# A change to a kernel

A Trainium2 kernel in Tile. Each change is traced through the code before it is run; then its result is given, and at the end why.

## The inputs

From the reference program:

~~~python
D_MODEL = 1024
BATCH = 1
SEQ = 256
DEPTH = 2
HG_HEADS = 8
HG_DK = 128
HG_DV = 128
HG_WIDTH = HG_HEADS * HG_DK
HG_CHUNK = 64
ATT_Q_HEADS = 16
ATT_KV_HEADS = 4
ATT_GROUP = ATT_Q_HEADS // ATT_KV_HEADS
ATT_HEAD_DIM = 64
ATT_WIDTH = ATT_Q_HEADS * ATT_HEAD_DIM
ATT_KV_WIDTH = ATT_KV_HEADS * ATT_HEAD_DIM
WINDOW = 128
ATT_BLOCK = 128
ROPE_THETA = 500000.0
ROPE_DIM = ATT_HEAD_DIM // 4
FFN_HIDDEN = ((8 * D_MODEL // 3 + 255) // 256) * 256
EPS = 1e-6
MIN_F = 1e-30
IN_SIZES = (HG_WIDTH, HG_WIDTH, HG_WIDTH, HG_WIDTH, ATT_WIDTH, ATT_KV_WIDTH, ATT_KV_WIDTH, D_MODEL, D_MODEL)
IN_COLS = 4 * HG_WIDTH + ATT_WIDTH + 2 * ATT_KV_WIDTH + 2 * D_MODEL
kernel_name = "hgrn2_swa_sink_gated_hybrid"
_drawn_inputs = setup_inputs
def setup_inputs(seed: int = 0) -> dict:
    key = jax.random.key(seed)
    ks = jax.random.split(key, 16)
    f32 = jnp.float32
    nrm = lambda k, shape, scale: jax.random.normal(k, shape, f32) * scale
    return {
        "x": nrm(ks[0], (BATCH, SEQ, D_MODEL), 1.0),
        "norm1": 1.0 + nrm(ks[1], (DEPTH, D_MODEL), 0.01),
        "w_in": nrm(ks[2], (DEPTH, D_MODEL, IN_COLS), D_MODEL ** -0.5),
        "lb_logits": nrm(ks[3], (DEPTH, HG_WIDTH), 0.5),
        "hg_norm": 1.0 + nrm(ks[4], (DEPTH, HG_WIDTH), 0.01),
        "attn_sinks": nrm(ks[5], (DEPTH, ATT_Q_HEADS), 0.5),
        "w_pa": nrm(ks[6], (DEPTH, HG_WIDTH, D_MODEL), HG_WIDTH ** -0.5),
        "w_pb": nrm(ks[7], (DEPTH, ATT_WIDTH, D_MODEL), ATT_WIDTH ** -0.5),
        "w_o": nrm(ks[8], (DEPTH, D_MODEL, D_MODEL), D_MODEL ** -0.5),
        "norm2": 1.0 + nrm(ks[9], (DEPTH, D_MODEL), 0.01),
        "w_gate": nrm(ks[10], (DEPTH, D_MODEL, FFN_HIDDEN), D_MODEL ** -0.5),
        "w_up": nrm(ks[11], (DEPTH, D_MODEL, FFN_HIDDEN), D_MODEL ** -0.5),
        "w_down": nrm(ks[12], (DEPTH, FFN_HIDDEN, D_MODEL), FFN_HIDDEN ** -0.5),
        "final_norm": 1.0 + nrm(ks[13], (D_MODEL,), 0.01),
    }
def setup_inputs(seed=0):
    import zlib
    import numpy as np
    out = dict(_drawn_inputs(seed))
    spreads = {}
    factors = {'norm1': 7.145,
     'lb_logits': 3.563,
     'hg_norm': 8.0,
     'attn_sinks': 6.415,
     'norm2': 5.518,
     'final_norm': 5.487}
    for name, (base, spread) in spreads.items():
        noise = np.random.default_rng([zlib.crc32(name.encode()), seed]).standard_normal(out[name].shape)
        drawn = base * np.exp(spread * noise) if base else spread * noise
        out[name] = __import__('jax').numpy.asarray(drawn.astype(out[name].dtype))
    for name, factor in factors.items():
        out[name] = (out[name] * factor).astype(out[name].dtype)
    return out
~~~

## The kernel

This version passes the check below.

~~~python
from contextlib import ExitStack
import concourse.bass as bass
import concourse.tile as tile
from concourse import mybir
from concourse._compat import with_exitstack
F32 = mybir.dt.float32
F32R = mybir.dt.float32r
BF16 = mybir.dt.bfloat16
U8 = mybir.dt.uint8
AF = mybir.ActivationFunctionType
ALU = mybir.AluOpType
AX = mybir.AxisListType
P = 128
D = 1024
S = 256
NT = S // P
DEPTH = 2
KT = D // P
HEADS = 8
QH = 16
KVH = 4
HD = 64
FFN = 2816
FB = FFN // P
EPS = 1e-6
MIN_F = 1e-30
NRAW, NW = 3, 5
YA, YB, YC, YS, YO, YP, YD, YE, YQ = 4, 3, 4, 2, 2, 2, 3, 2, 5
NEG = -1e30
C_HQ, C_HF, C_HI, C_HG, C_AQ, C_AK, C_GA, C_GB = 0, 1024, 2048, 3072, 4096, 5120, 5632, 6656
C_MASK, C_COS, C_SIN, C_DIAG, C_LEV = 0, 256, 288, 320, 352
C_COLS = C_LEV + 128
@with_exitstack
def trunk(ctx, tc, x, norm1, w_in, lb_logits, hg_norm, attn_sinks, w_pa, w_pb, w_o, norm2,
          w_gate, w_up, w_down, final_norm, const_f, out):
    nc = tc.nc
    pinned, pe_order = [False], [False]
    class Ordered:
        def __init__(self, engine):
            self.engine = engine
            self.always = engine is nc.tensor
        def __getattr__(self, name):
            call = getattr(self.engine, name)
            def issue(*args, **kw):
                ins = call(*args, **kw)
                return tc.keep_in_program_order(ins) if pinned[0] or self.always and pe_order[0] else ins
            return issue
    V, A, G, T = (Ordered(e) for e in (nc.vector, nc.scalar, nc.gpsimd, nc.tensor))
    hp = ctx.enter_context(tc.tile_pool(name="hp", bufs=1))
    hp.tile([P, 224], F32, tag="lead", name="lead")
    hp.tile([P, KT, 2, S], F32R, tag="xx", name="xx_lead")
    st = hp.tile([P, 8, P], F32, tag="st", name="st")
    cp = ctx.enter_context(tc.tile_pool(name="cp", bufs=1))
    rawp = ctx.enter_context(tc.tile_pool(name="rawp", bufs=NRAW))
    wp = ctx.enter_context(tc.tile_pool(name="wp", bufs=NW))
    big = ctx.enter_context(tc.tile_pool(name="big", bufs=6))
    sm = ctx.enter_context(tc.tile_pool(name="sm", bufs=2))
    pp = ctx.enter_context(tc.tile_pool(name="pp", bufs=2, space=bass.MemoryType.PSUM))
    def psum(name, tag="mm"):
        return pp.tile([P, 512], F32, tag=tag, name=name, bufs=4 if tag == "mm" else 2)
    def btile(shape, name, tag="b", dt=F32):
        return big.tile(shape, dt, tag=tag, name=name, bufs=6)
    def ztile(shape, name, tag="z", dt=F32):
        return sm.tile(shape, dt, tag=tag, name=name, bufs={"z": 4, "hx": 4, "rp": 2}[tag])
    xs = [cp.tile([P, D], F32, tag=f"x{t}", name=f"x{t}") for t in range(NT)]
    rows1 = cp.tile([16, P], F32, tag="rows1", name="rows1")
    nc.scalar.dma_start(rows1, norm1.rearrange("l (k p) -> (l k) p", p=P))
    nc.sync.dma_start(xs[0], x[0, 0:P, :])
    rows = cp.tile([96, P], F32, tag="rows", name="rows")
    ones = cp.tile([P, P], F32, tag="ones", name="ones")
    G.memset(ones, 1.0)
    ident = cp.tile([P, P], F32, tag="ident", name="ident")
    G.affine_select(out=ident, in_=ones, pattern=[[-1, P]], compare_op=ALU.is_equal, fill=0.0, base=0,
                    channel_multiplier=1)
    mhalf = cp.tile([P, 16], F32, tag="mhalf", name="mhalf")
    G.memset(mhalf, -0.5)
    first = cp.tile([P, 16], F32, tag="first", name="first")
    A.copy(first[:, 0:1], ones[:, 0:1])
    gps = psum("gps", "at")
    T.transpose(gps[:, :16], rows1, ident[:16, :16])
    g1 = cp.tile([P, DEPTH, KT], F32, tag="g1", name="g1")
    pinned[0] = True
    V.tensor_copy(g1, gps[:, :16].rearrange("p (l k) -> p l k", l=DEPTH))
    gcol = cp.tile([P, 3, 2, DEPTH, KT], F32, tag="gcol", name="gcol")
    g2, ghg, lbl = (gcol[:, i, 0] for i in range(3))
    lb = cp.tile([P, DEPTH, KT], F32, tag="lb", name="lb")
    oml = cp.tile([P, DEPTH, KT], F32, tag="oml", name="oml")
    cf = cp.tile([P, C_COLS], F32, tag="cf", name="cf")
    amask = cf[:, C_MASK:C_MASK + 256]
    nsink = cp.tile([P, DEPTH * QH], F32, tag="nsink", name="nsink")
    cp.tile([P, 16], F32, tag="fill", name="fill")
    cm = cp.tile([P, C_COLS - C_LEV], U8, tag="cm", name="cm")
    def tables():
        gp2 = psum("gp2", "at")
        T.transpose(gp2[:, :96], rows, ident[:96, :96])
        V.tensor_copy(gcol, gp2[:, :96].rearrange("p (a u l k) -> p a u l k", a=3, u=2, l=DEPTH))
        tc.keep_in_program_order(V.tensor_scalar(nsink, nsink, -1.0, None, ALU.mult))
        G.memset(st, 0.0)
        tc.keep_in_program_order(G.tensor_copy(cm, cf[:, C_LEV:C_COLS]))
        e = cp.tile([P, DEPTH, KT], F32, tag="lbe", name="lbe")
        mx = cp.tile([P, 2 * KT], F32, tag="lbm", name="lbm")[:, :KT]
        V.tensor_tensor(mx, lbl[:, 0], lbl[:, 1], ALU.max)
        for i in range(DEPTH):
            V.tensor_tensor(e[:, i], lbl[:, i], mx, ALU.subtract)
        A.activation(e, e, AF.Exp)
        V.tensor_tensor(mx, e[:, 0], e[:, 1], ALU.add)
        V.reciprocal(mx, mx)
        for i in range(DEPTH):
            V.tensor_tensor(e[:, i], e[:, i], mx, ALU.mult)
        V.tensor_tensor(lb[:, 0], e[:, 0], e[:, 0], ALU.subtract)
        V.tensor_tensor(lb[:, 1], e[:, 0], e[:, 1], ALU.add)
        V.tensor_tensor(lb[:, 1], lb[:, 1], e[:, 0], ALU.subtract)
        V.tensor_scalar(oml, lb, -1.0, 1.0, ALU.mult, ALU.add)
    groups = [(4 * i, min(4, FB - 4 * i)) for i in range((FB + 3) // 4)]
    def a_chunk(src, c):
        return [(src, 0, 4, 512 * c, 512), (src, 4, 4, 512 * c, 512)]
    plan = []
    for l in range(DEPTH):
        win = w_in[l]
        for c0 in (C_AK, C_AQ, C_AQ + 512, C_HI, C_HI + 512):
            plan += [(win, 0, 4, c0, 512), (win, 4, 4, c0, 512)]
        for g in range(2):
            for col in (C_HF, C_HQ):
                plan += [(win, 0, KT, col + 512 * g + 256 * b, 256) for b in range(2)]
        for c in range(2):
            plan += [(win, 0, 4, C_HG + 512 * c, 512), (win, 4, 4, C_HG + 512 * c, 512)]
        for c in range(2):
            plan += [(win, 0, 4, C_GB + 512 * c, 512), (win, 4, 4, C_GB + 512 * c, 512)] + a_chunk(w_pb[l], c)
        for c in range(2):
            plan += [(win, 0, 4, C_GA + 512 * c, 512), (win, 4, 4, C_GA + 512 * c, 512)]
        plan += [(w_pa[l], 4 * h, 4, 512 * c, 512) for h in range(2) for c in range(2)]
        plan += a_chunk(w_o[l], 0) + a_chunk(w_o[l], 1)
        for gi, (b0, nb) in enumerate(groups):
            for b in range(nb // 2):
                plan += [(w[l], 0, KT, (b0 + 2 * b) * P, 256) for w in (w_gate, w_up)]
            if gi:
                plan += [(w_down[l], groups[gi - 1][0], 4, 512 * c, 512) for c in range(2)]
        plan.append((w_down[l], groups[-1][0], 2, 0, D))
    raws, ready = [], []
    taken = [0]
    def load(j):
        src, k0, nk, c0, n = plan[j]
        raw = rawp.tile([P, nk, n], F32, tag="raw", name=f"raw{j}")
        step_ = nk // 2 if j < 2 else nk
        for k in range(0, nk, step_):
            nc.sync.dma_start(raw[:, k:k + step_], src[(k0 + k) * P:(k0 + k + step_) * P, c0:c0 + n].rearrange(
                "(k p) c -> p k c", p=P))
        if j == 0:
            nc.sync.dma_start(xs[1], x[0, P:2 * P, :])
        elif j == 1:
            nc.sync.dma_start(cf, const_f)
            G.memset(rows, 0.0)
            for i, vec in enumerate((norm2, hg_norm, lb_logits)):
                nc.scalar.dma_start(rows[32 * i:32 * i + 16, :], vec.rearrange("l (k p) -> (l k) p", p=P))
            nc.scalar.dma_start(nsink, attn_sinks.rearrange("l h -> (l h)").partition_broadcast(P))
        if nk == KT:
            parts = [raw[:, :, i * P:(i + 1) * P] for i in range(n // P)]
        elif n == 512:
            parts = [raw[:, 2 * i:2 * i + 2, :] for i in range(nk // 2)]
        else:
            parts = [raw[:, i:i + 1, :] for i in range(nk)]
        raws.extend(parts)
    loaded = [0]
    def ahead(n):
        while len(ready) < min(n, 2 * len(plan)):
            while loaded[0] < len(plan) and len(raws) < len(ready) + 4:
                load(loaded[0])
                loaded[0] += 1
            i = len(ready)
            shape = list(raws[i].shape)
            hi = wp.tile(shape, F32R, tag="wh", name=f"wh{i}")
            lo = wp.tile(shape, F32R, tag="wl", name=f"wl{i}")
            A.copy(hi, raws[i])
            V.tensor_tensor(lo, raws[i], hi.bitcast(F32), ALU.subtract)
            ready.append((hi, lo))
    def take(n):
        i = taken[0]
        ahead(i + max(n, NW - 1))
        taken[0] += n
        return ready[i:i + n]
    def used():
        done[0] += 1
        ahead(done[0] + NW - 1)
    done = [0]
    def mm3(ps, ah, al, wh, wl, first, last):
        T.matmul(ps, ah, wh, start=first, stop=False)
        T.matmul(ps, ah, wl, start=False, stop=False)
        T.matmul(ps, al, wh, start=False, stop=last)
    def form_a(pss, act, skew=False, ks=range(KT), first=True, last=True):
        ks = list(ks)
        units = take(len(ks) // 2)
        def one(i, t):
            (ah, al), kk = act(ks[i])
            wh, wl = units[i // 2]
            sl = slice(t * P, (t + 1) * P)
            mm3(pss[t], ah[:, kk, sl], al[:, kk, sl], wh[:, i % 2, :], wl[:, i % 2, :],
                first and i == 0, last and i == len(ks) - 1)
        if skew:
            for t in range(NT):
                for i in range(len(ks)):
                    one(i, t)
                    if t == NT - 1 and i % 2 == 1:
                        used()
                    if i % 2 == 1:
                        yield
        else:
            for i in range(len(ks)):
                for t in range(NT):
                    one(i, t)
                if i % 2 == 1:
                    used()
                yield
    def form_b(ps, n, unit, ks=range(KT)):
        wh, wl = unit
        def wide(k):
            T.matmul(ps, wh[:, k, :], n.xx[:, k], start=k == 0, stop=k == KT - 1)
        def narrow(k):
            T.matmul(ps[:, 0:S], wl[:, k, :], n.xx[:, k, 0, :], start=False, stop=False)
        for k0 in ks[::4]:
            for one in (wide, narrow) if k0 == 0 else (narrow, wide):
                for k in range(k0, k0 + 4):
                    one(k)
            yield
    def join(dst, ps):
        A.copy(dst, ps[:, S:])
        V.tensor_tensor(dst, ps[:, 0:S], dst, ALU.add)
    def split(hi, lo, src):
        A.copy(hi, src)
        V.tensor_tensor(lo, src, hi.bitcast(F32), ALU.subtract)
    def split_gain(hi, lo, ps, gain, name):
        tmp = ztile([P, 4, P], name, "rp")
        V.tensor_tensor(tmp, ps.rearrange("p (k c) -> p k c", k=4),
                        gain.rearrange("p (k o) -> p k o", o=1).to_broadcast([P, 4, P]), ALU.mult)
        split(hi, lo, tmp)
    def evac_scaled(dst, ps, r):
        A.activation(dst, ps, AF.Copy, scale=r)
    class Norm:
        def __init__(self, gain, name):
            self.gain, self.name = gain, name
            self.xx = hp.tile([P, KT, 2, S], F32R, tag="xx", name=f"xx_{name}")
            self.xh, self.xl = self.xx[:, :, 0, :], self.xx[:, :, 1, :]
            self.rb = sm.tile([P, 1, S], F32, tag="rb", name=f"rb_{name}", bufs=1)
            self.ss = sm.tile([P, NT, 3], F32, tag="ss", name=f"ss_{name}")
            self.r = [sm.tile([P, 1], F32, tag=f"r{t}", name=f"r_{name}{t}") for t in range(NT)]
        def act(self, k):
            return (self.xh, self.xl), k
        def square(self, t, c, sl=None):
            sl = sl or slice(512 * c, 512 * c + 512)
            junk = ztile([P, 512], f"junk_{self.name}{t}{c}", "rp", BF16)
            A.activation(junk[:, :sl.stop - sl.start], xs[t][:, sl], AF.Square, scale=D ** -0.5,
                         accum_out=self.ss[:, t, c:c + 1])
        def partial(self, t, c):
            V.tensor_scalar(self.ss[:, t, c:c + 1], self.ss[:, t, c:c + 1], self.ss[:, t, 0:1] if c else EPS, None,
                            ALU.add)
        def scale(self, t, last=1):
            r = self.r[t]
            V.tensor_tensor(r, self.ss[:, t, last - 1:last], self.ss[:, t, last:last + 1], ALU.add)
            G.tensor_tensor(r, r, mhalf[:, 0:1], ALU.pow)
        def turn(self, t, c):
            ps = psum(f"xp_{self.name}{t}{c}", "hg")
            for j in range(4):
                k = 4 * c + j
                T.transpose(ps[:, j * P:(j + 1) * P], xs[t][:, k * P:(k + 1) * P], ident)
            sl = slice(t * P, (t + 1) * P)
            ks = slice(4 * c, 4 * c + 4)
            split_gain(self.xh[:, ks, sl], self.xl[:, ks, sl], ps, self.gain[:, ks], f"xg_{self.name}{t}{c}")
        def part(self, t, c):
            self.turn(t, c)
            self.square(t, c)
            if c == 1:
                self.scale(t)
            else:
                self.partial(t, 0)
            yield 1
        def spread(self):
            rp = psum(f"rp_{self.name}", "at")
            for t in range(NT):
                dg = sm.tile([P, P], F32, tag="dg", name=f"dg_{self.name}{t}", bufs=1)
                tc.keep_in_program_order(V.tensor_scalar(dg, ident, self.r[t], None, ALU.mult))
                T.matmul(rp[:, t * P:(t + 1) * P], ones, dg, start=True, stop=True)
            A.copy(self.rb[:, 0, :], rp[:, :S])
        def wide(self):
            return self.rb.to_broadcast([P, 2, S])
    def halves(name, tags="rr"):
        return [tuple(btile([P, 4, S], f"{name}{n}{g}", tags[g], F32R) for n in "hl") for g in range(2)]
    def act_of(hv):
        return lambda k: (hv[k // 4], k % 4)
    sides = []
    def start(gen, wait=0):
        sides.append([gen, wait])
        return sides[-1]
    def step(side):
        try:
            side[1] = next(side[0])
        except StopIteration:
            if side in sides:
                sides.remove(side)
            side[0] = None
    def finish(side):
        while side[0] is not None:
            step(side)
    def run(gen):
        for _ in gen:
            for side in list(sides):
                side[1] -= 1
                if side[1] <= 0:
                    step(side)
    def layer(l, n1):
        act, rs, rb, spread = n1.act, n1.r, n1.wide(), n1.spread
        def proj(name, consume, a=act, skew=False):
            pss = [psum(f"{name}{l}_{t}") for t in range(NT)]
            it = form_a(pss, a, skew)
            if skew:
                for _ in range(KT // 2 - 1):
                    next(it)
                    yield
                next(it)
                consume(0, pss[0])
                yield
                yield from it
                consume(1, pss[1])
            else:
                yield from it
                for t in range(NT):
                    consume(t, pss[t])
        def rope(buf, nh, t):
            v3 = buf.rearrange("p (h d) -> p h d", d=HD)
            co = cf[:, C_COS + 16 * t:C_COS + 16 * t + 16].rearrange("p (o c) -> p o c", o=1)
            si = cf[:, C_SIN + 16 * t:C_SIN + 16 * t + 16].rearrange("p (o c) -> p o c", o=1)
            ta = ztile([P, QH, 16], f"ropa{l}{t}{nh}", "rp")
            tb = ztile([P, QH, 16], f"ropb{l}{t}{nh}", "rp")
            V.tensor_tensor(ta[:, :nh], v3[:, :nh, 0:16], co.to_broadcast([P, nh, 16]), ALU.mult)
            V.tensor_tensor(tb[:, :nh, 0:8], v3[:, :nh, 8:16], si[:, :, 0:8].to_broadcast([P, nh, 8]), ALU.mult)
            V.tensor_tensor(tb[:, :nh, 8:16], v3[:, :nh, 0:8], si[:, :, 8:16].to_broadcast([P, nh, 8]), ALU.mult)
            V.tensor_tensor(v3[:, :nh, 0:16], ta[:, :nh], tb[:, :nh], ALU.add)
        akv = [ztile([P, 512], f"akv{l}{t}", "hx") for t in range(NT)]
        kT = ztile([P, 2, S], f"kT{l}", "hx")
        aq = [btile([P, D], f"aq{l}{t}") for t in range(NT)]
        qT = [btile([P, 4, S], f"qT{l}{g}") for g in range(2)]
        v = [btile([P, D], f"v{l}{t}") for t in range(NT)]
        mix = [btile([P, D], f"mix{l}{t}") for t in range(NT)]
        gate = [btile([P, D], f"gate{l}{t}") for t in range(NT)]
        att = halves(f"att{l}")
        oT = halves(f"o{l}")
        mT = halves(f"m{l}", "rh")
        fqk = [[btile([P, 4, S], f"{n}{l}{g}", "h") for n in "fqk"] for g in range(2)]
        state = {}
        def keys():
            for t in range(NT):
                rope(akv[t][:, 0:256], KVH, t)
            yield 3
            kp = psum(f"kp{l}", "at").rearrange("p (a c) -> p a c", a=2)
            for t in range(NT):
                for a in range(2):
                    T.transpose(kp[:, a, t * P:(t + 1) * P], akv[t][:, a * P:(a + 1) * P], ident)
            A.copy(kT, kp)
        def queries(g):
            for t in range(NT):
                ps = psum(f"qp{l}{t}{g}", "at")
                for i in range(4):
                    T.transpose(ps[:, i * P:(i + 1) * P], aq[t][:, g * 512 + i * P:g * 512 + (i + 1) * P], ident)
                A.copy(qT[g][:, :, t * P:(t + 1) * P], ps.rearrange("p (i c) -> p i c", i=4))
        def attend(n):
            g, i0 = n // 2, 2 * (n % 2)
            s = state["sp"][:, n % 2]
            m = sm.tile([P, 4, 2, 2, 2], F32, tag="stat", name=f"stat{l}{n}", bufs=3)
            for t in range(NT):
                W = (t + 1) * P
                pss = [psum(f"qk{l}{n}{t}{u}", "hg" if t else "at") for u in range(2)]
                for i in range(2):
                    for u in range(2):
                        pr = slice(u * 64, u * 64 + 64)
                        T.matmul(pss[u][:, i * W:(i + 1) * W], qT[g][pr, i0 + i, t * P:(t + 1) * P], kT[pr, g, 0:W],
                                 start=True, stop=True)
                for i in range(2):
                    for u in range(2):
                        V.tensor_tensor_reduce(s[:, 2 * u + i, t * P:t * P + W], pss[u][:, i * W:(i + 1) * W],
                                               amask[:, 256 - W:256], op0=ALU.add, op1=ALU.max, scale=1.0,
                                               scalar=-3.0e38, accum_out=m[:, 0, t, u, i:i + 1])
            nsk = nsink.rearrange("p (l g u h) -> p l g u h", l=DEPTH, g=2, u=2)[:, l, g, :, i0:i0 + 2]
            for t in range(NT):
                V.scalar_tensor_tensor(m[:, 1, t], m[:, 0, t], -0.125, nsk, ALU.mult, ALU.min)
                V.tensor_tensor(m[:, 2, t], m[:, 1, t], nsk, ALU.subtract)
            for t in range(NT):
                for u in range(2):
                    for i in range(2):
                        sv = s[:, 2 * u + i, t * P:t * P + (t + 1) * P]
                        A.activation(sv, sv, AF.Exp, bias=m[:, 1, t, u, i:i + 1], scale=0.125,
                                     accum_out=m[:, 0, t, u, i:i + 1])
            state["exp"] = A.activation(m[:, 2], m[:, 2], AF.Exp).ins
            V.tensor_tensor(m[:, 3], m[:, 0], m[:, 2], ALU.add)
            V.reciprocal(m[:, 3], m[:, 3])
            for t in range(NT):
                for u in range(2):
                    for i in range(2):
                        sv = s[:, 2 * u + i, t * P:t * P + (t + 1) * P]
                        V.tensor_scalar(sv, sv, m[:, 3, t, u, i:i + 1], None, ALU.mult)
        def turn(n):
            s = state["sp"][:, n % 2]
            for u in range(2):
                ps = psum(f"pt{l}{n}{u}", "at")
                for i in range(2):
                    for t in range(NT):
                        T.transpose(ps[:, i * S + t * P:i * S + t * P + P], s[:, 2 * u + i, t * P:t * P + P], ident)
                A.copy(s[:, 2 * u:2 * u + 2, 0:S], ps.rearrange("p (i c) -> p i c", i=2))
            ps = psum(f"pt{l}{n}2", "hg")
            for i in range(4):
                T.transpose(ps[:, i * P:(i + 1) * P], s[:, i, 2 * P:3 * P], ident)
            A.copy(s[:, :, S:3 * P], ps.rearrange("p (i c) -> p i c", i=4))
        def values(n):
            g, pT = n // 2, state["sp"][:, n % 2]
            pos = [psum(f"pv{l}{n}{u}", "at") for u in range(2)]
            for u in range(2):
                vs = slice(256 + (2 * g + u) * HD, 256 + (2 * g + u + 1) * HD)
                for i in range(2):
                    o = pos[u][i * 64:i * 64 + 64, 0:S]
                    T.matmul(o, akv[0][:, vs], pT[:, 2 * u + i, 0:S], start=True, stop=False)
                    T.matmul(o[:, P:S], akv[1][:, vs], pT[:, 2 * u + i, S:3 * P], start=False, stop=True)
            for u in range(2):
                kk = 2 * u + n % 2
                split(att[g][0][:, kk, :], att[g][1][:, kk, :], pos[u][:, :S])
        def attention():
            state["sp"] = sm.tile([P, 2, 4, 384], F32, tag="sp", name=f"sp{l}", bufs=1)
            for t in range(NT):
                rope(aq[t], QH, t)
            yield YQ
            queries(0)
            yield 2
            for n in range(5):
                if n < 4:
                    attend(n)
                yield YA
                if n:
                    turn(n - 1)
                    yield YB
                    values(n - 1)
                if n == 1:
                    queries(1)
                yield YC
        def decays(g):
            f, q, k = fqk[g]
            with tc.issue_after(state["exp"]):
                A.activation(f, f, AF.Sigmoid)
                A.activation(k, q, AF.Sigmoid)
            V.tensor_tensor(q, q, k, ALU.mult)
            for i in range(4):
                h = 4 * g + i
                A.activation(f[:, i, :], f[:, i, :], AF.Identity, bias=lb[:, l, h:h + 1], scale=oml[:, l, h:h + 1])
            A.activation(k, f, AF.Identity, bias=ones[:, 0:1], scale=-1.0)
            V.tensor_scalar(f, f, MIN_F, None, ALU.max)
        def scores(g):
            f, q, k = fqk[g]
            sd = sm.tile([P, 8, 32], F32, tag="sd", name=f"sd{l}{g}", bufs=1)
            def mask(m, n, w):
                ap = cm[:, m:m + w].rearrange("p (o c) -> p o c", o=1)
                return ap.to_broadcast([P, n, w])
            def level(lev):
                ps = psum(f"lv{l}{g}{lev}", "hg")
                for i in range(8):
                    h, t = i // 2, i % 2
                    for j in range(4):
                        ts_ = slice(t * P + 32 * j, t * P + 32 * j + 32)
                        T.matmul(ps[32 * j:32 * j + 32, 32 * i:32 * i + 32], k[:, h, ts_], q[:, h, ts_],
                                 start=True, stop=True)
                return ps[:, :256].rearrange("p (i c) -> p i c", c=32)
            pk = sm.tile([P, 32, 80], F32, tag="sp", name=f"pk{l}{g}", bufs=1)
            qb = q.rearrange("p h (b c) -> p (h b) c", c=32)
            f4 = f.rearrange("p h (b n o) -> p (h b) n o", n=8, o=4)
            q4 = q.rearrange("p h (b n o) -> p (h b) n o", n=8, o=4)
            off = (0, 32, 56, 72)
            d = [pk[:, :, off[i]:off[i] + 8 * (4 - i)].rearrange("p b (n o) -> p b n o", n=8) for i in range(4)]
            A.copy(pk[:, :, 0:32], qb)
            for i in range(1, 4):
                V.tensor_tensor(d[i], d[i - 1][:, :, :, 1:], f4[:, :, :, 1:5 - i], ALU.mult)
            yield YE
            dm = cf[:, C_DIAG:C_DIAG + 32].rearrange("p (o c) -> p o c", o=1).to_broadcast([P, 4, 32])
            for half in range(2):
                ps = psum(f"lb{l}{g}{half}", "hg")[:, :320].rearrange("p (i c) -> p i c", c=80)
                for i in range(4):
                    h, t = 2 * half + i // 2, i % 2
                    for j in range(4):
                        ts_ = slice(t * P + 32 * j, t * P + 32 * j + 32)
                        T.matmul(ps[32 * j:32 * j + 32, i, :], k[:, h, ts_], pk[:, 8 * h + 4 * t + j, :],
                                 start=True, stop=True)
                sh = sd[:, 4 * half:4 * half + 4, :]
                V.tensor_tensor(sh, ps[:, :, 0:32], dm, ALU.mult)
                s4 = sh.rearrange("p i (n o) -> p i n o", o=4)
                for i in range(1, 4):
                    w = 8 * (4 - i)
                    V.copy_predicated(s4[:, :, :, i:], mask(80 + off[i] - 32, 4, w).rearrange(
                        "p i (n o) -> p i n o", n=8), ps[:, :, off[i]:off[i] + w].rearrange(
                        "p i (n o) -> p i n o", n=8))
                if half == 0:
                    yield 1
            for i in range(4):
                V.tensor_tensor(q4[:, :, :, i], d[i][:, :, :, 0], f4[:, :, :, 0], ALU.mult)
            fu = f.rearrange("p h (n u) -> p (h n) u", u=2)
            ku = k.rearrange("p h (n u) -> p (h n) u", u=2)
            V.tensor_tensor(ku[:, :, 0], ku[:, :, 0], fu[:, :, 1], ALU.mult)
            V.tensor_tensor(fu[:, :, 0], fu[:, :, 0], fu[:, :, 1], ALU.mult)
            fu = f.rearrange("p h (n u m) -> p (h n) u m", u=2, m=2)
            ku = k.rearrange("p h (n u m) -> p (h n) u m", u=2, m=2)
            V.tensor_tensor(ku[:, :, 0], ku[:, :, 0], fu[:, :, 1, 0:1].to_broadcast([P, 256, 2]), ALU.mult)
            V.tensor_tensor(fu[:, :, 0, 0], fu[:, :, 0, 0], fu[:, :, 1, 0], ALU.mult)
            yield YS
            p2 = sm.tile([P, 64, 24], F32, tag="sp", name=f"p2{l}{g}", bufs=1)
            qg = q.rearrange("p h (n b c) -> p (h n) b c", b=4, c=4)
            kg = k.rearrange("p h (n u b c) -> p (h n u) b c", u=2, b=2, c=4)
            fg = f.rearrange("p h (n b c) -> p (h n) b c", b=4, c=4)
            e1, e2, e3 = (p2[:, :, a:b].rearrange("p n (b c) -> p n b c", c=4) for a, b in ((0, 12), (12, 20), (20, 24)))
            A.copy(e1, qg[:, :, 1:4])
            V.tensor_tensor(e2, e1[:, :, 1:3], fg[:, :, 1:3, 0:1].to_broadcast([P, 64, 2, 4]), ALU.mult)
            V.tensor_tensor(e3, e2[:, :, 1:2], fg[:, :, 1:2, 0:1].to_broadcast([P, 64, 1, 4]), ALU.mult)
            yield YS
            ps = psum(f"lc{l}{g}", "hg")[:, :384].rearrange("p (i n c) -> p i n c", n=2, c=24)
            for i in range(8):
                h, t = i // 2, i % 2
                for j in range(4):
                    ts_ = slice(t * P + 32 * j, t * P + 32 * j + 32)
                    u = 16 * h + 8 * t + 2 * j
                    T.matmul(ps[32 * j:32 * j + 32, i], k[:, h, ts_], p2[:, u:u + 2, :], start=True, stop=True)
            s3 = sd.rearrange("p i (n c) -> p i n c", c=16)
            for a, b, c, o in ((0, 12, 4, 0), (12, 20, 8, 24), (20, 24, 12, 40)):
                V.copy_predicated(s3[:, :, :, c:], mask(o, 8, 2 * (b - a)).rearrange("p i (n c) -> p i n c", n=2),
                                  ps[:, :, :, a:b])
            t0 = fg[:, :, 0, 0:1].to_broadcast([P, 64, 4])
            V.tensor_tensor(qg[:, :, 1], qg[:, :, 1], t0, ALU.mult)
            V.tensor_tensor(qg[:, :, 2], e2[:, :, 0], t0, ALU.mult)
            V.tensor_tensor(qg[:, :, 3], e3[:, :, 0], t0, ALU.mult)
            fu = f.rearrange("p h (n b c) -> p (h n) b c", b=2, c=4)
            V.tensor_tensor(kg[:, :, 0], kg[:, :, 0], fu[:, :, 1, 0:1].to_broadcast([P, 128, 4]), ALU.mult)
            V.tensor_tensor(fu[:, :, 0, 0], fu[:, :, 0, 0], fu[:, :, 1, 0], ALU.mult)
            fu = f.rearrange("p h (n b c) -> p (h n) b c", b=2, c=8)
            kg = k.rearrange("p h (n b c) -> p (h n) b c", b=2, c=8)
            V.tensor_tensor(kg[:, :, 0], kg[:, :, 0], fu[:, :, 1, 0:1].to_broadcast([P, 64, 8]), ALU.mult)
            V.tensor_tensor(fu[:, :, 0, 0], fu[:, :, 0, 0], fu[:, :, 1, 0], ALU.mult)
            yield YS
            m = 16
            while m <= 64:
                nb = S // (2 * m)
                qv = q.rearrange("p h (n u m) -> p (h n) u m", u=2, m=m)
                kv_ = k.rearrange("p h (n u m) -> p (h n) u m", u=2, m=m)
                fv = f.rearrange("p h (n u m) -> p (h n) u m", u=2, m=m)
                if m <= 16:
                    lv = level(m)
                    ops = lambda: V.copy_predicated(sd, mask(48, 8, 32), lv)
                elif m == 32:
                    ps = psum(f"lv{l}{g}32", "hg")[:, :256].rearrange("p (i c) -> p i c", c=32)
                    for i in range(8):
                        h, t = i // 2, i % 2
                        for j in range(2):
                            a = t * P + 64 * j
                            T.matmul(ps[64 * j:64 * j + 32, i, :], k[:, h, a:a + 32], q[:, h, a + 32:a + 64],
                                     start=True, stop=True)
                    for j in range(2):
                        A.copy(st[64 * j:64 * j + 32, :, 64 * j + 32:64 * j + 64], ps[64 * j:64 * j + 32])
                    for j in range(4):
                        pr = slice(32 * j, 32 * j + 32)
                        A.copy(st[pr, :, pr], sd[pr])
                    ops = None
                else:
                    ps = psum(f"lv{l}{g}64", "hg").rearrange("p (i c) -> p i c", c=64)
                    for i in range(8):
                        h, t = i // 2, i % 2
                        T.matmul(ps[0:64, i, :], k[:, h, t * P:t * P + 64], q[:, h, t * P + 64:t * P + P],
                                 start=True, stop=True)
                    A.copy(st[0:64, :, 64:128], ps[0:64])
                    ops = None
                if m < 64:
                    bc = [P, 4 * nb, m]
                    V.tensor_tensor(qv[:, :, 1], qv[:, :, 1], fv[:, :, 0, 0:1].to_broadcast(bc), ALU.mult)
                    V.tensor_tensor(kv_[:, :, 0], kv_[:, :, 0], fv[:, :, 1, 0:1].to_broadcast(bc), ALU.mult)
                    V.tensor_tensor(fv[:, :, 0, 0], fv[:, :, 0, 0], fv[:, :, 1, 0], ALU.mult)
                else:
                    q4 = q.rearrange("p h (n m) -> p h n m", m=m)
                    k4 = k.rearrange("p h (n m) -> p h n m", m=m)
                    f4 = f.rearrange("p h (n m) -> p h n m", m=m)
                    V.tensor_tensor(q4[:, :, 3], q4[:, :, 3], f4[:, :, 2, 0:1].to_broadcast([P, 4, m]), ALU.mult)
                    V.tensor_tensor(k4[:, :, 0], k4[:, :, 0], f4[:, :, 1, 0:1].to_broadcast([P, 4, m]), ALU.mult)
                if ops is not None:
                    ops()
                yield YS
                m *= 2
            ps = psum(f"lx{l}{g}", "hg").rearrange("p (i c) -> p i c", c=P)
            for h in range(4):
                T.matmul(ps[:, h, :], k[:, h, 0:P], q[:, h, P:S], start=True, stop=True)
            sx = ztile([P, 4, P], f"sx{l}{g}", "hx")
            A.copy(sx, ps)
            state["sx", g] = sx
        def outputs(g):
            sx = state["sx", g]
            sqs = []
            for t in range(NT):
                ps = psum(f"o{l}{g}{t}", "hg").rearrange("p (h c) -> p h c", c=P)
                for h in range(4):
                    hh = 4 * g + h
                    vs = slice(hh * P, hh * P + P)
                    if t == 1:
                        T.matmul(ps[:, h, :], sx[:, h, :], v[0][:, vs], start=True, stop=False)
                    T.matmul(ps[:, h, :], st[:, 2 * h + t, :], v[t][:, vs], start=(t == 0), stop=True)
                sq = ztile([P, 4, P], f"sq{l}{g}{t}", "hx")
                ss = sm.tile([P, 2, 4], F32, tag="oss", name=f"oss{l}{g}{t}", bufs=4)
                for h in range(4):
                    A.activation(sq[:, h, :], ps[:, h, :], AF.Square, accum_out=ss[:, 0, h:h + 1])
                V.tensor_scalar(ss[:, 0], ss[:, 0], 1.0 / P, EPS, ALU.mult, ALU.add)
                G.tensor_tensor(ss[:, 1], ss[:, 0], mhalf[:, 0:4], ALU.pow)
                for h in range(4):
                    hh = 4 * g + h
                    V.scalar_tensor_tensor(sq[:, h, :], ps[:, h, :], ss[:, 1, h:h + 1],
                                           gate[t][:, hh * P:hh * P + P], ALU.mult, ALU.mult)
                sqs.append(sq)
                yield YO
            yield YP
            for t in range(NT):
                tp = psum(f"ot{l}{g}{t}", "hg")
                for h in range(4):
                    T.transpose(tp[:, h * P:(h + 1) * P], sqs[t][:, h, :], ident)
                sl = slice(t * P, (t + 1) * P)
                split_gain(oT[g][0][:, :, sl], oT[g][1][:, :, sl], tp, ghg[:, l, 4 * g:4 * g + 4], f"og{l}{g}{t}")
                yield 2
        def recurrence():
            while atd[0] is not None:
                yield 1
            for g in range(2):
                decays(g)
            yield YD
            for g in range(2):
                yield from scores(g)
                yield 2
                yield from outputs(g)
        yield from proj("akv", lambda t, ps: evac_scaled(akv[t], ps, rs[t]), skew=True)
        ksd = start(keys(), 1)
        for c in range(2):
            yield from proj(f"aq{c}", lambda t, ps: evac_scaled(
                aq[t][:, c * 512:(c + 1) * 512].rearrange("p (i u d) -> p u i d", u=2, d=HD),
                ps.rearrange("p (u i d) -> p u i d", u=2, d=HD), rs[t]))
        if l == 0:
            tables()
        finish(ksd)
        atd = start(attention(), 1)
        for c in range(2):
            if c == 1:
                spread()
            yield from proj(f"v{c}", lambda t, ps: evac_scaled(v[t][:, c * 512:(c + 1) * 512], ps, rs[t]))
        for g in range(2):
            for dst in fqk[g][:2]:
                for b in range(2):
                    units = take(2)
                    for i in range(2):
                        ps = psum(f"pb{l}{g}{b}{i}")
                        yield from form_b(ps, n1, units[i])
                        join(dst[:, 2 * b + i], ps)
                        used()
                    V.tensor_tensor(dst[:, 2 * b:2 * b + 2], dst[:, 2 * b:2 * b + 2], rb, ALU.mult)
        rec = start(recurrence(), 1)
        def put_gate(c):
            def f_(t, ps):
                dst = gate[t][:, c * 512:(c + 1) * 512]
                A.activation(dst, ps, AF.Sigmoid, scale=rs[t])
                V.scalar_tensor_tensor(dst, ps, rs[t], dst, ALU.mult, ALU.mult)
            return f_
        for c in range(2):
            yield from proj(f"gate{c}", put_gate(c))
        def opened(col, c):
            sg = [ztile([P, 512], f"sg{l}{col}{c}{t}") for t in range(NT)]
            yield from proj(f"g{col}{c}", lambda t, ps: A.activation(sg[t], ps, AF.Sigmoid, scale=rs[t]))
            return sg
        finish(atd)
        for c in range(2):
            sg = yield from opened("b", c)
            yield from proj(f"yb{c}", lambda t, ps: V.tensor_tensor(
                mix[t][:, c * 512:(c + 1) * 512], ps, sg[t], ALU.mult), act_of(att))
        def merge(c, t, ps, sg):
            d = mix[t][:, c * 512:(c + 1) * 512]
            V.tensor_tensor(sg, ps, sg, ALU.mult)
            V.tensor_tensor(d, d, sg, ALU.add)
        def turn_mix(c, t):
            d = mix[t][:, c * 512:(c + 1) * 512]
            tp = psum(f"mt{l}{c}{t}", "hg")
            for j in range(4):
                T.transpose(tp[:, j * P:(j + 1) * P], d[:, j * P:(j + 1) * P], ident)
            ts_ = slice(t * P, (t + 1) * P)
            split(mT[c][0][:, :, ts_], mT[c][1][:, :, ts_], tp.rearrange("p (a c) -> p a c", a=4))
        sga = []
        for c in range(2):
            sga.append((yield from opened("a", c)))
        pya = [[psum(f"ya{l}{c}{t}") for t in range(NT)] for c in range(2)]
        for c in range(2):
            yield from form_a(pya[c], act_of(oT), ks=range(4), last=False)
        finish(rec)
        yield from form_a(pya[0], act_of(oT), ks=range(4, 8), first=False)
        for t in range(NT):
            merge(0, t, pya[0][t], sga[0][t])
        it = form_a(pya[1], act_of(oT), True, range(4, 8), first=False)
        next(it)
        turn_mix(0, 0)
        yield
        next(it)
        merge(1, 0, pya[1][0], sga[1][0])
        yield
        next(it)
        turn_mix(0, 1)
        yield
        next(it)
        merge(1, 1, pya[1][1], sga[1][1])
        yield
        for _ in it:
            pass
        n2 = Norm(g2[:, l], f"n2_{l}")
        parts = []
        def put_x(c):
            def f_(t, ps):
                sl = slice(c * 512, (c + 1) * 512)
                V.tensor_tensor(xs[t][:, sl], ps, xs[t][:, sl], ALU.add)
                parts.append(start(n2.part(t, c), 2))
            return f_
        def turns():
            turn_mix(1, 0)
            yield 2
            turn_mix(1, 1)
        tsd = start(turns(), 1)
        it = proj("wo0", put_x(0), act_of(mT), True)
        next(it)
        yield
        finish(tsd)
        yield from it
        yield from proj("wo1", put_x(1), act_of(mT), True)
        for p_ in parts:
            finish(p_)
        rs2, rb2, spread2 = n2.r, n2.wide(), n2.spread
        acc = [[psum(f"acc{l}{t}{c}", "at" if t == 0 else "hg") for c in range(2)] for t in range(NT)]
        def gate_up(gi, b, ah, al):
            first = gi == 0 and b == 0
            pg = [psum(f"pg{l}{gi}{b}{i}") for i in range(2)]
            pu = [psum(f"pu{l}{gi}{b}{i}") for i in range(2)]
            z = ztile([P, 2, S], f"zg{l}{gi}{b}")
            sgm = ztile([P, 2, S], f"sgm{l}{gi}{b}")
            def mid():
                V.tensor_tensor(z, z, rb2, ALU.mult)
                A.activation(sgm, z, AF.Sigmoid)
                V.tensor_tensor(z, z, sgm, ALU.mult)
            units = take(4)
            if first:
                for ks in (range(KT // 2), range(KT // 2, KT)):
                    yield from form_b(pg[0], n2, units[0], ks)
                    yield from form_b(pu[0], n2, units[2], ks)
                join(z[:, 0], pg[0])
                spread2()
                yield from form_b(pg[1], n2, units[1])
                join(z[:, 1], pg[1])
                mid()
                join(sgm[:, 0], pu[0])
                used()
                used()
                yield from form_b(pu[1], n2, units[3])
                join(sgm[:, 1], pu[1])
                used()
                used()
            else:
                for i in range(2):
                    yield from form_b(pg[i], n2, units[i])
                    join(z[:, i], pg[i])
                    used()
                mid()
                for i in range(2):
                    yield from form_b(pu[i], n2, units[2 + i])
                    join(sgm[:, i], pu[i])
                    used()
            V.tensor_tensor(z, z, sgm, ALU.mult)
            split(ah[:, 2 * b:2 * b + 2], al[:, 2 * b:2 * b + 2], z)
        def down(item, ts_, c, units, tell):
            b0, nb, ah, al = item
            for k in range(nb):
                for t in ts_:
                    sl = slice(t * P, (t + 1) * P)
                    if nb == 4:
                        wh, wl = (w[:, k % 2, :] for w in units[k // 2])
                    else:
                        wh, wl = (w[:, 0, c * 512:(c + 1) * 512] for w in units[k])
                    mm3(acc[t][c], ah[:, k, sl], al[:, k, sl], wh, wl, b0 + k == 0, b0 + k == FB - 1)
                if tell and (k % 2 == 1 or nb == 2):
                    used()
                yield
        pend = []
        for gi, (b0, nb) in enumerate(groups):
            ah = btile([P, 4, S], f"ah{l}{gi}", "r", F32R)
            al = btile([P, 4, S], f"al{l}{gi}", "r", F32R)
            for b in range(nb // 2):
                yield from gate_up(gi, b, ah, al)
            pend.append((b0, nb, ah, al))
            if gi and gi < len(groups) - 1:
                item = pend.pop(0)
                for c in range(2):
                    yield from down(item, range(NT), c, take(2), True)
        ua = take(4)
        end = l == DEPTH - 1
        nx = Norm(g1[:, 0 if end else l + 1], f"n1_{l + 1}")
        parts = []
        if end:
            gfin = btile([P, D], "gfin")
            nc.scalar.dma_start(gfin, final_norm.partition_broadcast(P))
        ub = None
        for t in range(NT):
            for c in range(2):
                yield from down(pend[0], [t], c, ua[2 * c:2 * c + 2], t == 1)
                if ub is None:
                    ub = take(2)
                yield from down(pend[1], [t], c, ub, t == 1 and c == 1)
                sl = slice(c * 512, (c + 1) * 512)
                if not end:
                    V.scalar_tensor_tensor(xs[t][:, sl], acc[t][c], rs2[t], xs[t][:, sl], ALU.mult, ALU.add)
                    parts.append(start(nx.part(t, c), 2))
                    continue
                cuts = [(512 * c, 512 * c + 512)] if c == 0 else [(512, 768), (768, 1024)]
                for i, (lo, hi) in enumerate(cuts):
                    sl = slice(lo, hi)
                    V.scalar_tensor_tensor(xs[t][:, sl], acc[t][c][:, lo - 512 * c:hi - 512 * c], rs2[t],
                                           xs[t][:, sl], ALU.mult, ALU.add)
                    nx.square(t, c + i, sl)
                if c == 0:
                    V.tensor_tensor(xs[t][:, 0:512], xs[t][:, 0:512], gfin[:, 0:512], ALU.mult)
                nx.partial(t, c)
            if end:
                nx.scale(t, 2)
                V.tensor_tensor(xs[t][:, 512:D], xs[t][:, 512:D], gfin[:, 512:D], ALU.mult)
                A.activation(xs[t][:, 0:512], xs[t][:, 0:512], AF.Copy, scale=nx.r[t])
                nc.scalar.dma_start(out[0, t * P:(t + 1) * P, 0:512], xs[t][:, 0:512])
                V.tensor_scalar(xs[t][:, 512:D], xs[t][:, 512:D], nx.r[t], None, ALU.mult)
                nc.sync.dma_start(out[0, t * P:(t + 1) * P, 512:D], xs[t][:, 512:D])
        for p_ in parts:
            finish(p_)
        return nx
    load(0)
    loaded[0] = 1
    nx = Norm(g1[:, 0], "n1_0")
    nx.turn(0, 0)
    ahead(1)
    nx.turn(0, 1)
    ahead(2)
    nx.square(0, 0)
    nx.partial(0, 0)
    nx.square(0, 1)
    nx.scale(0)
    ahead(3)
    pinned[0] = False
    def second():
        pe_order[0] = True
        nx.turn(1, 0)
        nx.turn(1, 1)
        pe_order[0] = False
        nx.square(1, 0)
        nx.partial(1, 0)
        nx.square(1, 1)
        nx.scale(1)
        yield 1
    start(second(), 1)
    for l in range(DEPTH):
        hold = []
        def whole():
            hold.append((yield from layer(l, nx)))
        run(whole())
        nx = hold[0]
_INS = ["x", "norm1", "w_in", "lb_logits", "hg_norm", "attn_sinks", "w_pa", "w_pb", "w_o", "norm2",
        "w_gate", "w_up", "w_down", "final_norm"]
def constants():
    import numpy as np
    cf = np.zeros((P, C_COLS), np.float32)
    q = np.arange(P)[:, None]
    s = np.arange(P)[None, :]
    cf[:, C_MASK:C_MASK + P] = np.where(s > q, 0.0, NEG)
    cf[:, C_MASK + P:C_MASK + 2 * P] = np.where(s <= q, 0.0, NEG)
    half = 8
    inv = np.float32(500000.0) ** (-np.arange(half, dtype=np.float32) * np.float32(2.0) / np.float32(16))
    for t in range(NT):
        ang = (np.arange(t * P, (t + 1) * P, dtype=np.float32)[:, None] * inv[None, :]).astype(np.float32)
        co, si = np.cos(ang), np.sin(ang)
        cf[:, C_COS + 16 * t:C_COS + 16 * t + 16] = np.concatenate([co, co], 1)
        cf[:, C_SIN + 16 * t:C_SIN + 16 * t + 16] = np.concatenate([-si, si], 1)
    sp = np.arange(P)[:, None] % 32
    tt = np.arange(32)[None, :]
    cf[:, C_DIAG:C_DIAG + 32] = (sp == tt)
    c = C_LEV
    for i in range(1, 4):
        cols = np.array([16 * n + o for n in range(2) for o in range(4 * i, 16)])[None, :]
        cf[:, c:c + cols.shape[1]] = (sp // 4 == cols // 4 - i)
        c += cols.shape[1]
    cf[:, c:c + 32] = (tt >= 16) & (sp < 16)
    c += 32
    for i in range(1, 4):
        cols = np.array([4 * n + o for n in range(8) for o in range(i, 4)])[None, :]
        cf[:, c:c + cols.shape[1]] = (sp == cols - i)
        c += cols.shape[1]
    return cf
def kernel(**inputs):
    import numpy as np
    import concourse.bacc as bacc
    from concourse.bass_utils import run_bass_kernel_spmd
    nc = bacc.Bacc("TRN2", target_bir_lowering=False, num_devices=1)
    arrays = {f"in_{n}": np.ascontiguousarray(inputs[n]) for n in _INS}
    arrays["in_cf"] = constants()
    args = [nc.dram_tensor(n, a.shape, mybir.dt.from_np(a.dtype), kind="ExternalInput").ap()
            for n, a in arrays.items()]
    o = nc.dram_tensor("out_0", (1, S, D), F32, kind="ExternalOutput").ap()
    with tile.TileContext(nc) as tc:
        trunk(tc, *args, o)
    r = run_bass_kernel_spmd(nc, [arrays], core_ids=[0])
    return r.results[0]["out_0"]
~~~

## The check

Each version is built for the chip and then run in the instruction-level simulator with its race detector on. The run must end, and the outputs must be finite and agree with the reference within bounds. A version can fail by a data race, a semaphore race, a deadlock, NaN or inf, wrong values, a read of memory that it has not written, or a refusal by the build. The simulator fills memory that was never written with NaN and refuses most reads of bytes that still belong to an earlier tile. Tile gives a tile its slot at its first write; tiles of one tag take their slots in the order in which the code first writes them, while other ready work may be reordered; a deadlock over slots is found when the kernel is built. The race detector takes semaphore waits and drains, with what follows from them, as order. Queue order serves between TensorE's matmuls and transposes, except in the row-tile case below; on another engine it does not order a compute instruction's write after an earlier compute instruction's read, whatever the distance. It also counts as data races, when nothing orders them, two engines on one PSUM bank and 32-partition quadrant, reads included; two matmuls from different row tiles of one tiling mode into one bank and quadrant; and two Pool instructions in which different Q7 cores both read or both write the same 16 partitions, the cores being counted from each operand's start partition. A wait on an engine's compute instruction covers its earlier compute instructions. Most reads of SBUF or PSUM bytes last written under another tensor's name are refused, padding included.

## Change 1, to the kernel above

~~~diff
--- before.py
+++ after.py
@@ -25,6 +25,7 @@
 EPS = 1e-6
 MIN_F = 1e-30
 NRAW, NW = 3, 5
+SHIFT = 8
 YA, YB, YC, YS, YO, YP, YD, YE, YQ = 4, 3, 4, 2, 2, 2, 3, 2, 5
 NEG = -1e30
 C_HQ, C_HF, C_HI, C_HG, C_AQ, C_AK, C_GA, C_GB = 0, 1024, 2048, 3072, 4096, 5120, 5632, 6656
@@ -136,7 +137,7 @@
             if gi:
                 plan += [(w_down[l], groups[gi - 1][0], 4, 512 * c, 512) for c in range(2)]
         plan.append((w_down[l], groups[-1][0], 2, 0, D))
-    raws, ready = [], []
+    raws, ready, rooms = [], [], []
     taken = [0]
     def load(j):
         src, k0, nk, c0, n = plan[j]
@@ -167,9 +168,13 @@
                 load(loaded[0])
                 loaded[0] += 1
             i = len(ready)
-            shape = list(raws[i].shape)
-            hi = wp.tile(shape, F32R, tag="wh", name=f"wh{i}")
-            lo = wp.tile(shape, F32R, tag="wl", name=f"wl{i}")
+            nk, n = raws[i].shape[1:]
+            if n == P:
+                hi = wp.tile([P, nk, n], F32R, tag="wh", name=f"wh{i}")
+                lo = wp.tile([P, nk, n], F32R, tag="wl", name=f"wl{i}")
+            else:
+                rooms.append([wp.tile([P, nk, n + 2 * SHIFT], F32R, tag=f"w{c}", name=f"w{c}{i}") for c in "hl"])
+                hi, lo = (room[:, :, SHIFT:SHIFT + n] for room in rooms[-1])
             A.copy(hi, raws[i])
             V.tensor_tensor(lo, raws[i], hi.bitcast(F32), ALU.subtract)
             ready.append((hi, lo))
~~~

### Trace

1. The diff, hunk by hunk.
 - Hunk 1 adds the constant `SHIFT = 8`.
 - Hunk 2 adds a Python list `rooms`.
 - Hunk 3, inside `ahead(n)`, replaces `shape = list(raws[i].shape)` by `nk, n = raws[i].shape[1:]`. Units with `n == P` keep their allocation. The others allocate `[P, nk, n + 16]` under tags `wh`/`wl` and use the view `[:, :, 8:8+n]`. It touches pool `wp`, tags `wh` and `wl`, 5 slots each, and the name `n`.

2. Shapes of the units. `load` makes three kinds of parts: `[P,8,128]` for `nk == KT`, `[P,2,512]`, and `[P,1,1024]` for the last `w_down` entry. The tiles were 4096 bytes in all three cases. They are now 4096, 2·528·4 = 4224, and 1040·4 = 4160 bytes. The largest sets the slot, so `wp` grows by 128·10 = 1280 bytes.

3. Does that still fit? Bytes per partition:
 - `hp`: 896 + 16384 + 4096 = 21376.
 - `cp`: x 8192, four of 512 = 2048, `gcol` 384, `cf` 1920, `nsink` 128, `cm` 128, and eight of 64 (mhalf, first, g1, lb, oml, fill, lbe, lbm) = 512, so 13312.
 - `rawp`: 3·8192 = 24576.
 - `wp`: 10·4224 = 42240.
 - `big`: tags b, r, h, 18·4096 = 73728.
 - `sm`: z 8192, hx 8192, rp 4096, rb 1024, ss 64, r0/r1 128, dg 512, stat 384, sp 12288, sd 1024, oss 128, so 36032.
 The sum is 211264. The Trainium skill's SBUF page gives about 208 KiB usable, about 212,800 bytes. About 1,500 bytes remain, so space does not refuse it.

4. Are the views legal and fully written? `A.copy(hi, raws[i])` has equal shapes on both sides, and `V.tensor_tensor(lo, ...)` likewise. The start is 32 bytes in, a multiple of 4. `form_a` reads `wh[:, i % 2, :]`, 512 contiguous columns of the view. `down` reads `wh[:, 0, c*512:(c+1)*512]`, inside 1024. The 8-column margins are neither written nor read. `form_b` reads only the `[P,8,128]` units. Values and initialization hold.

5. Is `n` free to be rebound? The function is `def ahead(n):` and its loop is `while len(ready) < min(n, 2 * len(plan)):`. The condition is evaluated again on every trip, and `nk, n = raws[i].shape[1:]` now overwrites the argument. The inner loop over `loaded[0]` does not use `n`. So the target count is replaced by a column count after the first trip.

6. Plan length. One layer has 10 + 8 + 4 + 8 + 4 + 4 + 4 = 42 entries before the FFN, then 22 for gate/up, 10 for `w_down`, and 1 last, so 75. Two layers make 150, and `2 * len(plan)` is 300.

7. Run the first call, `ahead(1)`, after `nx.turn(0, 0)`.
 - Trip i = 0: 0 < min(1, 300). `raws` is filled, unit 0 is `[P,2,512]`, `n` becomes 512, and `ready` has 1. Formerly the loop stopped here.
 - Now 1 < min(512, 300), so i = 1 follows, and so on to i = 4, which fills the five slots.
 - Trip i = 5 asks for a sixth `wh` and a sixth `wl`.
 - At i = 20 the first HF unit sets `n` to 128, and 21 < 128 holds. The loop therefore goes on to at least 128 units before this single call returns.

8. Is that only deep prefetch that other ready work can pass? Slots are given at first write, and matmuls traced later could be scheduled while copy 5 waits. Unpinned, such a trace might survive. But `pinned[0] = True` stands from before `g1`'s copy until after `ahead(3)`. `issue` therefore applies `tc.keep_in_program_order(ins)` to every `A.copy(hi...)` and `V.tensor_tensor(lo...)` of this call. They keep their place ahead of the later pinned Vector and Scalar work.

9. What must happen before `wh5`/`wl5` get a slot? Units 0's tiles must be released by all their readers. Besides the `lo` subtraction in `ahead`, which reads `wh0`, these are the `akv` matmuls in `form_a` with `skew=True`: t = 0 and t = 1 both use `units[0]`. The t = 1 matmul reads `ah[:, kk, 128:256]`, that is `xh`/`xl` for row block 1. These are written by `nx.turn(1, 0)` in `second()`, through `split_gain`, whose `tmp` is a `ztile` of tag `rp`.

10. Can `turn(1, 0)` go first, being unpinned on Vector? Its `tmp` `xg_n1_01..` is a later tile of tag `rp` than the `tmp` of `nx.turn(0, 1)`, which is traced right after `ahead(1)`. Tiles of one tag are first written in code order, so `turn(0, 1)`'s `V.tensor_tensor(tmp, ...)` must come before. That instruction is pinned on Vector and sits behind all the `lo` subtractions of the call, `lo5` among them. The `rp` junk tiles of the pinned `nx.square(0, ...)` are in the same line too.

11. The cycle closes: `lo5` waits for the release of `wl0`. `wl0` waits for the t = 1 matmul of `akv`, and that waits for `turn(1, 0)`'s split. The split waits for `turn(0, 1)`'s first write of its `rp` tile, and that is held in program order behind `lo5`. No schedule breaks it. The t = 0 matmuls of unit 2 and above need `xh[:, 4:8]` from `turn(0, 1)` as well, a second knot of the same kind.

12. Remaining places. `raws` stays bounded by `len(ready) + 4`, and the raw slots alone add no cycle before unit 5. The names `w{c}{i}` are unique, and the comprehension's `c` shadows nothing used. Nothing here fails ahead of the slot cycle, and `rooms` has no reader elsewhere.

13. Weighing. The margins, the sizes and the operand starts are sound. The rebinding of `n` is certain on every schedule and is met while the kernel is built, before any value exists to compare. Forecast: the scheduler should report a deadlock over the `wh`/`wl` slots.

Verdict before the run: it deadlocks (chance of passing: 3 in 100).

### Result

The version deadlocked.

~~~text
DeadlockException: Deadlock detected!
Tile xp_n1_011_839 (needed by I-840, InstMatmult from kernel.py::46) is waiting for a slot of tag 'hg' of pool 'pp' (bufs=2); all of that tag's slots are held by xp_n1_001_775, xp_n1_010_830.
Tile wh5_157 (needed by I-159, InstTensorCopy from kernel.py::46) is waiting for a slot of tag 'wh' of pool 'wp' (bufs=5); all of that tag's slots are held by wh0_131, wh1_137, wh2_141, wh3_147, wh4_151.
Tile raw5_165 (needed by I-166, InstDMACopy from kernel.py::147) is waiting for a slot of tag 'raw' of pool 'rawp' (bufs=3); all of that tag's slots are held by raw2_135, raw3_145, raw4_155.
If the tiles on a line above must be live at the same time, raise bufs= for their tag or give some of them another tag.
  line 909, in kernel: with tile.TileContext(nc) as tc:
~~~

## Trying a fix

Step 5 found it: `nk, n = raws[i].shape[1:]` overwrites the argument of `ahead`. The message agrees with steps 7 to 11: `wh5` wants a sixth slot while `wh0` to `wh4` hold all five. The column count needs its own name.

~~~diff
--- before.py
+++ after.py
@@ -169,11 +169,11 @@
                 loaded[0] += 1
             i = len(ready)
-            nk, n = raws[i].shape[1:]
-            if n == P:
-                hi = wp.tile([P, nk, n], F32R, tag="wh", name=f"wh{i}")
-                lo = wp.tile([P, nk, n], F32R, tag="wl", name=f"wl{i}")
+            nk, cols = raws[i].shape[1:]
+            if cols == P:
+                hi = wp.tile([P, nk, cols], F32R, tag="wh", name=f"wh{i}")
+                lo = wp.tile([P, nk, cols], F32R, tag="wl", name=f"wl{i}")
             else:
-                rooms.append([wp.tile([P, nk, n + 2 * SHIFT], F32R, tag=f"w{c}", name=f"w{c}{i}") for c in "hl"])
-                hi, lo = (room[:, :, SHIFT:SHIFT + n] for room in rooms[-1])
+                rooms.append([wp.tile([P, nk, cols + 2 * SHIFT], F32R, tag=f"w{c}", name=f"w{c}{i}") for c in "hl"])
+                hi, lo = (room[:, :, SHIFT:SHIFT + cols] for room in rooms[-1])
             A.copy(hi, raws[i])
             V.tensor_tensor(lo, raws[i], hi.bitcast(F32), ALU.subtract)
~~~

With `cols` separate, `ahead(1)` stops after unit 0 and the passing version's trace order returns. The margins stay: unread, with views starting 32 bytes in and fully written by copy and subtraction. Slots of 4224 bytes bring the total to 211264 of about 212,800 bytes. The remaining risk is a hidden fault from the shifted addresses or strided views, which the deadlock would have kept from showing; it looks small. Chance of passing: 92 in 100.

The patched version passed the check.

The run confirms that a separate name `cols` removes the deadlock and that the wider slots and the views starting 8 columns in pass the check; the patched version was not run on a chip. It cures the fault, adds no order and gives up no part of the change. The patch is one hunk that renames one variable in two runs of lines, and both were tested together. No other printed line of `ahead` rebinds the argument.

## Why change 1 failed

A `while` condition is evaluated again on each trip, so an assignment in the body to a name it uses moves the bound; this comes from the code. Slot order within a tag and `tc.keep_in_program_order` then turn too much prefetch into a deadlock. The loop and the pinning stand in the passing kernel too; there the line `shape = list(raws[i].shape)` left the argument alone.

On a chip. The build stops while the instructions are being ordered, so no program exists and nothing reaches a chip.

The trace in hindsight. Steps 5 and 7 decided it, and steps 8 to 10 hold the order that closes the cycle. Two side claims are false. Step 11, "The t = 0 matmuls of unit 2 and above need `xh[:, 4:8]`": of the five units that hold slots, only units 2 and 3 do; unit 4 starts `aq0` and reads k = 0 and 1. Step 12, "`raws` stays bounded by `len(ready) + 4`": each load adds two parts, so with one ready unit and four raws the test 4 < 5 loads again and gives six, `len(ready) + 5`. The counts of 75 entries, 300 units and 211264 bytes recount correctly. The first result answers the question of step 8: some later work did pass the waiting copies, since `xp_n1_001` and `xp_n1_010` hold slots, but not enough to free a `wh` slot. The pass of the patched version bears out steps 3 and 4 on space and views for the check.

To carry over. When an edit inside a prefetch helper unpacks a shape into short names, check each name against the helper's arguments and its loop condition. Then count the tiles that the first call requests against `bufs`, above all where the call's instructions are kept in program order.
